# A change to a kernel

A Trainium2 kernel in Tile. Each change is traced through the code before it is run; then its result is given, and at the end why.

## The inputs

From the reference program:

~~~python
D_MODEL = 1024
BATCH = 1
SEQ = 256
DEPTH = 2
D_MIX = D_MODEL
SSD_INNER = D_MIX // 2
SSD_HEAD_DIM = 64
SSD_HEADS = SSD_INNER // SSD_HEAD_DIM
SSD_GROUPS = 2
SSD_STATE = 128
SSD_CONV = 4
SSD_CHUNK = 128
SSD_XBC = SSD_INNER + 2 * SSD_GROUPS * SSD_STATE
POOL_WIDTH = D_MIX // 4
POOL_GROUPS = 4
POOL_GROUP_DIM = POOL_WIDTH // POOL_GROUPS
ATTN_WIDTH = D_MIX - SSD_INNER - POOL_WIDTH
ATTN_HEAD_DIM = 64
ATTN_HEADS = ATTN_WIDTH // ATTN_HEAD_DIM
ROPE_DIM = ATTN_HEAD_DIM // 4
ROPE_THETA = 500000.0
MOBA_BLOCK = 256
MOBA_TOPK = 3
MOBA_QCHUNK = 64
D_FF = 2816
RMS_EPS = 1e-6
OFF_Z = 0
OFF_XBC = OFF_Z + SSD_INNER
OFF_DT = OFF_XBC + SSD_XBC
OFF_POOL = OFF_DT + SSD_HEADS
OFF_Q = OFF_POOL + POOL_WIDTH
OFF_K = OFF_Q + ATTN_WIDTH
OFF_V = OFF_K + ATTN_WIDTH
IN_COLS = OFF_V + ATTN_WIDTH
GRID_W = 64
CTX_LEN = 256
HEAD_DIM = 64
N_HEADS_A = 8
N_KV_A = 2
N_HEADS_B = 8
N_KV_B = 2
G_A = N_HEADS_A // N_KV_A
G_B = N_HEADS_B // N_KV_B
QA = N_HEADS_A * HEAD_DIM
def setup_inputs(seed=0):
    out = dict(first_inputs(seed))
    for name, value in second_inputs(seed + 1).items():
        if name != "x":
            out[name + "_2"] = value
    return out
def setup_inputs(seed=0):
    import zlib
    import numpy as np
    out = dict(_drawn_inputs(seed))
    spreads = {}
    factors = {'conv_b': 4.274,
     'ctx_2': 6.201,
     'ada_b_2': 4.182,
     'norm1_g_2': 3.318,
     'norm2_g_2': 3.616,
     'qnorm_a_2': 8.0,
     'knorm_a_2': 8.0,
     'qnorm_b_2': 8.0,
     'knorm_b_2': 8.0,
     'sink_b_2': 8.0}
    for name, (base, spread) in spreads.items():
        noise = np.random.default_rng([zlib.crc32(name.encode()), seed]).standard_normal(out[name].shape)
        drawn = base * np.exp(spread * noise) if base else spread * noise
        out[name] = jnp.asarray(drawn.astype(out[name].dtype))
    for name, factor in factors.items():
        out[name] = (out[name] * factor).astype(out[name].dtype)
    return out
~~~

## The kernel

This version passes the check below. Parts that the changes do not touch are left out, as marked.

~~~python
from contextlib import ExitStack
import numpy as np
import concourse.bass as bass
import concourse.tile as tile
from concourse import mybir
from concourse._compat import with_exitstack
F32 = mybir.dt.float32
F32R = mybir.dt.float32r
BF16 = mybir.dt.bfloat16
I32 = mybir.dt.int32
AF = mybir.ActivationFunctionType
OP = mybir.AluOpType
AX = mybir.AxisListType
PSUM = bass.MemoryType.PSUM
T = 256
D = 1024
DFF = 2816
DFE = 3584
NE = 8
EPS = 1e-6
NEG = -1e30
RAW_BUFS = 5
WT_BUFS = 7
HOT = 30
CAP = 3
STEPS = 99
ACC_BUFS = 5
MOE_AHEAD = 5
TAIL = 7
def _cols(*ranges):
    return np.concatenate([np.arange(a, b) for a, b in ranges])
def _chunked(name, idx, n_k, widths):
    out, c0 = [], 0
    for w in widths:
        nk = 2048 // w
        out.append([(name, idx, k0, nk, c0, w, None) for k0 in range(0, n_k, nk)])
        c0 += w
    return out
def _ff(gate, up, down, idx, dff):
    n = dff // 512
    widths = [512] * n + ([dff - 512 * n] if dff % 512 else [])
    out = []
    for a, b in zip(_chunked(gate, idx, 8, widths), _chunked(up, idx, 8, widths)):
        out += a + b
    out += _chunked(down, idx, dff // 128, [1024])[0]
    return out
_MIX_COLS = [_cols((1800, 2312)), _cols((1544, 1800), (2312, 2568)), _cols((512, 1024)), _cols((1024, 1536)),
             _cols((0, 512))]
_ATT_COLS = [_cols((512, 640), (1280, 1408), (640, 768), (1408, 1536)), _cols((0, 512)), _cols((768, 1280))]
_CONV_COLS = [_cols((1024, 1536)), _cols((2048, 2560)), _cols((0, 512))] + list(_cols(*[r for i in range(4, 8) for r in (
    (1024 + 128 * i, 1152 + 128 * i), (2048 + 128 * i, 2176 + 128 * i), (128 * i, 128 * i + 128))]).reshape(3, 512))
_OUT_K = [4, 6, 0, 2]
_ADA = [(0, 1, 0), (0, 0, 0), (0, 1, 1), (0, 0, 1), (0, 2, 0), (0, 4, 0), (0, 3, 0), (0, 5, 0),
        (1, 1, 0), (1, 0, 0), (1, 2, 0), (1, 4, 0), (1, 3, 0), (1, 5, 0)]
def _by_cols(name, idx, col_lists):
    return [(name, idx, k0, 4, 0, 512, c) for c in col_lists for k0 in (0, 4)]
# ... lines 57 to 66 left out
    for ff, tiles in block1:
        n = share.pop(0) if ff else 0
        at = [4 + i * (20 if share else 17) // n for i in range(n)]
# ... lines 70 to 83 left out
def _fill(dst, inputs, t):
    name, idx, k0, nk, c0, w, cols = t
    m = inputs[name][idx]
    if name == "attn_w_out_2":
        m = m.reshape(2, 2, 4, 64, D).transpose(0, 2, 1, 3, 4).reshape(D, D)
    m = m[k0 * 128:(k0 + nk) * 128]
    m = m[:, c0:c0 + w] if cols is None else m[:, cols]
    dst.reshape(128, nk, w)[...] = m.reshape(nk, 128, w).transpose(1, 0, 2)
def _pp(v):
    return np.moveaxis(v.reshape(-1, 128), 0, 1)
# ... lines 94 to 111 left out
def _pack_rows(i):
    return {
        "ff1_post0": i["ff1_norm_post"][0], "ff1_post1": i["ff1_norm_post"][1],
        "mix_post0": i["mix_norm_post"][0], "mix_post1": i["mix_norm_post"][1],
        "ff2_post0": i["ff2_norm_post"][0], "ff2_post1": i["ff2_norm_post"][1],
        "n1_0": i["norm1_g_2"][0], "n1_1": i["norm1_g_2"][1],
        "n2_0": i["norm2_g_2"][0], "n2_1": i["norm2_g_2"][1],
        **{f"ada_b{l}{v}": i["ada_b_2"][l][1024 * v:1024 * v + 1024] for l in range(2) for v in range(6)},
    }
def _pack_small(i):
    return {
        "dt_bias0": i["dt_bias"][0], "dt_bias1": i["dt_bias"][1],
        "a_log0": i["a_log"][0], "a_log1": i["a_log"][1],
        "d_skip0": i["d_skip"][0], "d_skip1": i["d_skip"][1],
        "qa": i["qnorm_a_2"][0], "qb": i["qnorm_b_2"][0],
        "ka": i["knorm_a_2"][0], "kb": i["knorm_b_2"][0],
        "sink": i["sink_b_2"][0],
    }
# ... lines 130 to 162 left out
    def whole(parts):
        return {k: np.ascontiguousarray(v, dtype=f) for k, v in parts.items()}
    return whole(out), whole(moe), band.reshape(128, 1088), tri
def _offsets(parts):
    out, o = {}, 0
    for k, v in parts.items():
        w = v.shape[-1]
        out[k] = (o, o + w)
        o += w
    return out
class _Weights:
    def __init__(self, nc, raw_pool, wt_pool, dram, kinds, on_ada=None, start=0):
        self.nc, self.raw_pool, self.wt_pool, self.dram, self.kinds = nc, raw_pool, wt_pool, dram, kinds
        self.on_ada = on_ada
        self.raw, self.parts = {}, []
        self.n_dma = self.n_split = start
        self.half = 0
        self.live = 0
    def load(self, upto):
        while self.n_dma < min(upto, len(self.kinds)):
            t = self.raw_pool.tile([128, 2048], F32, name="raw")
            self.nc.sync.dma_start(t, self.dram[self.n_dma])
            self.raw[self.n_dma] = t
            self.n_dma += 1
    def pump(self, n=1, cap=CAP):
        nc = self.nc
        while n and self.n_split < len(self.kinds):
# ... lines 190 to 196 left out
            else:
                src = raw[:, 1024 * self.half:1024 * self.half + 1024]
                hi = self.wt_pool.tile([128, 1024], F32R, name="whi")
                lo = self.wt_pool.tile([128, 1024], F32R, name="wlo")
# ... lines 201 to 211 left out
    def take(self, w):
        if not self.parts:
            self.pump(cap=WT_BUFS)
        hi, lo = self.parts.pop(0)
        k = 1024 // w
        return hi.rearrange("p (k n) -> p k n", k=k), lo.rearrange("p (k n) -> p k n", k=k)
    def done(self, n=1):
        self.live -= n
@with_exitstack
def decoder_kernel(ctx: ExitStack, tc: tile.TileContext, x, start, ctx_in, weights, pp, rows, small, cc, cm, band, tri, out,
                   kinds, offs, stop=None):
    nc = tc.nc
    V, S, G, PE = nc.vector, nc.scalar, nc.gpsimd, nc.tensor
    const = ctx.enter_context(tc.tile_pool(name="const", bufs=1))
    rawp = ctx.enter_context(tc.tile_pool(name="rawp", bufs=RAW_BUFS))
    wtp = ctx.enter_context(tc.tile_pool(name="wtp", bufs=WT_BUFS))
    keep = ctx.enter_context(tc.tile_pool(name="keep", bufs=1))
    nrm = ctx.enter_context(tc.tile_pool(name="nrm", bufs=1))
    acc = ctx.enter_context(tc.tile_pool(name="acc", bufs=ACC_BUFS, space=PSUM))
    tps = ctx.enter_context(tc.tile_pool(name="tps", bufs=8 - ACC_BUFS, space=PSUM))
    drm = ctx.enter_context(tc.tile_pool(name="drm", bufs=1, space=bass.MemoryType.DRAM))
    h = [keep.tile([128, D], F32, name=f"h{t}") for t in range(2)]
    nc.sync.dma_start(h[0], x[0:128])
    st0 = const.tile([128, 136], F32, name="st0")
    nc.sync.dma_start(st0, start)
    ident = st0[:, 0:128]
    cct = const.tile([128, cc.shape[1]], F32, name="cct")
    ppt = const.tile([128, pp.shape[1]], F32, name="ppt")
    smt = const.tile([128, small.shape[1]], F32, name="smt")
    def P(name):
        a, b = offs["pp"][name]
        return ppt[:, a:b]
    def C(name):
        a, b = offs["cc"][name]
        return cct[:, a:b]
    def SM(name):
        a, b = offs["small"][name]
        return smt[:, a:b]
    half = const.tile([128, 8], F32, name="half")
    V.memset(half, -0.5)
    owners, n_banks = [None] * ACC_BUFS, 0
    def bank(name="acc"):
        nonlocal n_banks
        own = owners[n_banks % ACC_BUFS]
        if own is not None:
            owners[n_banks % ACC_BUFS] = None
            drain(*own)
        t = acc.tile([128, 512], F32, name=name, tag="acc")
        number[id(t)] = n_banks, t
        n_banks += 1
        return t
    number = {}
    def reads(g, tiles, stage=None):
        for t in tiles:
            owners[number.pop(id(t))[0] % ACC_BUFS] = g, stage
        return g
    def tbank(name="tp"):
        return tps.tile([128, 512], F32, name=name, tag="tp")
    def r32(a):
        return a.bitcast(F32)
    def mm3(o, ah, al, bh, bl, start, stop):
        PE.matmul(o, ah, bh, start=start, stop=False)
        PE.matmul(o, ah, bl, start=False, stop=False)
        PE.matmul(o, al, bh, start=False, stop=stop)
    bg = []
    stages = {}
    def advance(g):
        try:
            with tc.high_priority(HOT) if g in fin and HOT else ExitStack():
                next(g)
            stages[g] += 1
            return True
        except StopIteration:
            bg.remove(g)
            del stages[g]
            return False
    def tick(n=1, pump=1):
        for _ in range(n):
            for _ in range(STEPS):
                if bg:
                    advance(bg[0])
            W.pump(pump)
    def add(g):
        bg.append(g)
        stages[g] = 0
        return g
    def drain(g=None, stage=None):
        if g is not None and g not in stages:
            return
        while bg:
            first = bg[0]
            while not (first is g and stage is not None and stages[g] >= stage):
                if not advance(first):
                    break
            if first is g:
                break
    scratch = drm.tile([14, D], F32, name="scratch")
    ada = {"n": 0, "k": 0, "acc": None, "pool": None}
    sil = const.tile([128, 16], F32, name="sil")
    def ada_finish(n, a):
        l, v, _ = _ADA[n]
        pool = ada["pool"]
        b = pool.tile([64, 512], F32, name="adab", tag="adab")
# ... lines 315 to 317 left out
        if v in (1, 4):
            g = pool.tile([64, 512], F32, name="adag", tag="adag")
# ... lines 320 to 337 left out
    def on_ada(raw):
        k = ada["k"]
        if k == 0:
            if ada["open"] is not None:
                drain(ada["open"])
            ada["acc"] = ada["pool"].tile([128, D], F32, name="adaacc", tag="adaacc")
        a = ada["acc"]
# ... lines 345 to 356 left out
    W = _Weights(nc, rawp, wtp, weights, kinds, on_ada)
    masks = const.tile([128, 4, 128], F32R, name="masks")
# ... lines 359 to 365 left out
    def square(a, ss, scale):
        w = a.shape[-1]
        junk = nrm.tile([128, 512], BF16, name="junk", tag="junk")
        S.activation(junk[:, :w], a, AF.Square, scale=scale, accum_out=ss)
    def root(ss, eps, n=1):
        r = nrm.tile([128, 2], F32, name="rs", tag="rs", bufs=4)
        if n == 2:
            V.tensor_scalar(r[:, 0:1], ss[:, 0:1], ss[:, 1:2], eps, OP.add, OP.add)
        else:
            V.tensor_scalar(r[:, 0:1], ss[:, 0:1], eps, None, OP.add)
        G.tensor_tensor(r[:, 1:2], r[:, 0:1], half[:, 0:1], OP.pow)
        return r[:, 1:2]
    def sums():
        return nrm.tile([128, 2], F32, name="ss", tag="ss", bufs=4)
    def turned(xn, xh, xl, t, gain, bias=None):
        for q in range(2):
# ... lines 382 to 393 left out
            else:
                m = nrm.tile([128, 4, 128], F32, name="mod", tag="nt", bufs=2)
# ... lines 396 to 401 left out
    def pre_norm(t, xT, gain, bias=None, src=None, ss=None):
        if src is not None:
            xn = nrm.tile([128, D], F32, name="xn", tag="xn")
# ... lines 405 to 413 left out
        if src is None:
            xn = nrm.tile([128, D], F32, name="xn", tag="xn")
# ... lines 416 to 418 left out
    def residual(t, ps, row, factor=None):
# ... lines 420 to 428 left out
        for j in range(2):
            sl = slice(512 * j, 512 * j + 512)
            m = nrm.tile([128, 512], F32, name="nt", tag="nt", bufs=2)
# ... lines 432 to 441 left out
    def new_xT():
        return tuple(keep.tile([128, 2, 8, 128], F32R, name=n, tag=n) for n in ("xh", "xl"))
    def then(row, factor, gain=None, bias=None, nxt=None):
        new = []
        def next_xT():
            nonlocal xT
            if not new:
                new.append(new_xT())
                xT = new[0]
            return xT
        def finish(t, ps):
            ss = yield from residual(t, ps, row, factor)
            if gain is not None:
                yield from pre_norm(t, next_xT, gain, bias, ss=ss)
            if nxt is not None:
                yield from nxt(t, ss)
        return finish
    def load_row(src, name="row"):
        r = keep.tile([128, D], F32, name=name, tag="row")
        nc.sync.dma_start(r, src.partition_broadcast(128))
        return r
    def row_of(name):
        return rows[offs["rows"][name]]
    def mul_tok(o, x_, k0, w, t, first, last):
        xh, xl = x_
        wh, wl = w
        nk = wh.shape[1]
        for k in range(nk):
            mm3(o, xh[:, t, k0 + k], xl[:, t, k0 + k], wh[:, k], wl[:, k], first and k == 0, last and k == nk - 1)
    def chunk_tok(x_, w, after=None):
        nk = 1024 // w
        ps = [bank() for _ in range(2)]
        for i in range(8 // nk):
            wt = W.take(w)
            for t in range(2):
                mul_tok(ps[t][:, :w], x_, i * nk, wt, t, i == 0, (i + 1) * nk == 8)
                if t == 1:
                    W.done()
                tick()
        return ps
    def pair_head(widths, free_a=True, after_a=None):
        drain(fin[0])
        x_ = xT
        wa, wb = widths
# ... lines 486 to 490 left out
        for t in range(2):
            if t == 1:
                drain(fin[1])
            pa[t] = bank()
            for i in range(na):
# ... lines 496 to 518 left out
    def out_tok(y_, ktiles, n_tail, finish, ready=None):
# ... lines 520 to 522 left out
        def part(i, wt, t):
            for j in range(2):
                js = slice(512 * j, 512 * j + 512)
                mm3(ps[t][j], yh[:, t, ktiles[i]], yl[:, t, ktiles[i]], wt[0][:, 0, js], wt[1][:, 0, js],
                    i == 0, i == n - 1)
        for i in range(n - n_tail):
            if ready and i in ready:
                drain(ready[i])
            wt = W.take(1024)
            for t in range(2):
# ... lines 533 to 535 left out
                tick()
        drain()
        tail = []
        for t in range(2):
# ... lines 540 to 547 left out
    def phase(name, side=None):
        return tc.tile_pool(name=name, bufs=1, side=side, reuse_waits="tile")
    def ff(dff, finish, mid=None):
        nkt = dff // 128
        with phase("hid", "right") as hp, ExitStack() as es:
            hh = hp.tile([128, 2, nkt, 128], F32R, name="hh")
            hl = hp.tile([128, 2, nkt, 128], F32R, name="hl")
            if mid is None:
                ada["pool"] = es.enter_context(phase("adp"))
            with phase("ffp") as fp:
                if mid is not None:
                    ada["pool"] = fp
                hidden_tok(nkt, hh, hl, dff, fp)
                drain()
            if mid is not None:
                mid()
            out_tok((hh, hl), list(range(nkt)), TAIL, finish)
    def hidden_tok(nkt, hh, hl, dff, fp):
        def gates(g, w, a):
            for t in range(2):
                s = fp.tile([128, 512], F32, name="act", tag="act", bufs=4)
                S.activation(s[:, :w], g[t][:, :w], AF.Tanh, scale=0.5)
                a.append(s)
            yield
            for t in range(2):
                V.scalar_tensor_tensor(a[t][:, :w], a[t][:, :w], 1.0, g[t][:, :w], OP.add, OP.mult)
        def hidden(u, w, a):
            for t in range(2):
                V.scalar_tensor_tensor(a[t][:, :w], a[t][:, :w], 0.5, u[t][:, :w], OP.mult, OP.mult)
            yield
        def turn(a, w, k0):
            yield
            n = w // 128
            for t in range(2):
                tp = tbank()
                for j in range(n):
                    PE.transpose(tp[:, 128 * j:128 * j + 128], a[t][:, 128 * j:128 * j + 128], ident)
                tv = tp[:, :w].rearrange("p (k n) -> p k n", k=n)
                o = hh[:, t, k0:k0 + n]
                S.activation(o, tv, AF.Copy)
                V.tensor_sub(hl[:, t, k0:k0 + n], tv, r32(o))
                yield
# ... lines 590 to 603 left out
    def dump(tiles):
        drain()
        for t, a in enumerate(tiles):
            nc.sync.dma_start(out[t * 128:(t + 1) * 128], a)
    def mixer(l, finish):
        nonlocal xT
        with phase("mix") as mp:
            bnd = mp.tile([128, 4, 272], F32, name="bnd")
            nc.sync.dma_start(bnd, band.rearrange("p (g n) -> p g n", g=4))
            yh = mp.tile([128, 2, 8, 128], F32R, name="yh")
            yl = mp.tile([128, 2, 8, 128], F32R, name="yl")
# ... lines 615 to 617 left out
            for t in range(2):
                a = mp.tile([128, 8, 64], F32, name="qk", tag=f"qk{t}")
                S.activation(a, pq[t].rearrange("p (h d) -> p h d", h=8), AF.Copy)
                qk.append(a)
            for t in range(2):
                a = mp.tile([128, 512], F32, name="uv", tag=f"uv{t}")
                S.activation(a, pu[t], AF.Copy)
                uv.append(a)
            def rope():
                for t in range(2):
                    a = qk[t]
                    u = mp.tile([128, 2, 8, 16], F32, name="ro", tag="ro")
                    for i, tab in enumerate(("rope1c", "rope1s")):
                        V.tensor_tensor(u[:, i], a[:, :, 0:16],
                                        C(tab)[:, None, 16 * t:16 * t + 16].to_broadcast([128, 8, 16]), OP.mult)
                    V.tensor_add(a[:, :, 0:8], u[:, 0, :, 0:8], u[:, 1, :, 8:16])
                    V.tensor_add(a[:, :, 8:16], u[:, 0, :, 8:16], u[:, 1, :, 0:8])
                    yield
            def small_weights():
                V.tensor_scalar(cw[:, 0:32], P(f"conv_w{l}"), 0.5, None, OP.mult)
                V.tensor_scalar(cw[:, 32:40], P(f"conv_b{l}"), 0.5, None, OP.mult)
                wd = P(f"w_dt{l}").rearrange("p (k n) -> p k n", k=8)
                V.tensor_copy(wdh, wd)
                V.tensor_sub(wdl, wd, r32(wdh))
                S.activation(an, SM(f"a_log{l}"), AF.Exp)
                V.tensor_scalar(an, an, -1.0, None, OP.mult)
                yield
            cw = mp.tile([128, 40], F32, name="cw")
            wdh = mp.tile([128, 8, 8], F32R, name="wdh")
            wdl = mp.tile([128, 8, 8], F32R, name="wdl")
            an = mp.tile([128, 8], F32, name="an")
            add(small_weights())
            g_rope = add(rope())
            def conv(xp, cv, c):
# ... lines 652 to 659 left out
                th = nrm.tile([128, 4, T], F32, name="th", tag="xn")
# ... lines 661 to 664 left out
            def project_conv(c):
                wts = []
                xp = mp.tile([128, 4, T + 3], F32, name="xp", tag="xp", bufs=2)
                G.memset(xp[:, :, 0:3], 0.0)
                cv = mp.tile([128, 4, T], F32, name="cv", tag=f"cv{c}")
# ... lines 670 to 684 left out
            cx, g_cx = project_conv(0)
            drain(g_rope)
            qkT = mp.tile([128, 4, T], F32, name="qkT", tag="qkT")
            for t in range(2):
# ... lines 689 to 694 left out
            dt = mp.tile([128, 16], F32, name="dt")
            sp = mp.tile([128, 5, 16], F32, name="sp")
            am = mp.tile([128, 16], F32, name="am")
            dT = mp.tile([8, T], F32, name="dT")
# ... lines 699 to 703 left out
            def scores(t):
                nk = 128 * (t + 1)
                banks = [bank() for _ in range(2)]
                views = [ps.rearrange("p (j n) -> p j n", j=2)[:, :, 0:nk] for ps in banks]
                late = masks[:, 2 - t:3].rearrange("p a n -> p (a n)")
                for v in views:
                    PE.matmul(v, identr, late[:, None, :].to_broadcast([128, 2, nk]), start=True, stop=False)
                for hd in range(4):
                    b = 64 * (hd % 2)
                    PE.matmul(views[hd % 2][:, hd // 2], qkT[b:b + 64, hd // 2, 128 * t:128 * t + 128],
                              qkT[b:b + 64, 2 + hd // 2, 0:nk], start=False, stop=hd >= 2, tile_position=(b, 0))
                return views, banks
            def softmax(t, banks):
                nk = 128 * (t + 1)
                if t == 0:
                    p = mp.tile([128, 4, nk], F32, name="p", tag="qk0")
                else:
                    p = nrm.tile([128, 4, nk], F32, name="p", tag="xn")
                pa.append(p)
                mx = mp.tile([128, 4], F32, name="mx", tag="mx", bufs=2)
                sm = mp.tile([128, 4], F32, name="sm", tag="sm", bufs=2)
                for hp in range(2):
                    V.tensor_reduce(mx[:, hp:hp + 3:2], banks[hp], axis=AX.X, op=OP.max)
                V.tensor_scalar(mx, mx, -0.125, None, OP.mult)
                yield
                for hd in range(4):
                    S.activation(p[:, hd], banks[hd % 2][:, hd // 2], AF.Exp, scale=0.125, bias=mx[:, hd:hd + 1],
                                 accum_out=sm[:, hd:hd + 1])
                yield
# ... lines 733 to 755 left out
            sc = [scores(t) for t in range(2)]
            drain(g_cx)
            pa = []
            for t in range(2):
                reads(add(softmax(t, sc[t][0])), sc[t][1], 2)
            def pool():
# ... lines 762 to 771 left out
                mT = nrm.tile([128, 512], F32, name="mT", tag="nt", bufs=2)
# ... lines 773 to 789 left out
            acs = mp.tile([128, 32], F32, name="acs")
            nac = mp.tile([128, 16], F32, name="nac")
            dec = mp.tile([128, 8], F32, name="dec")
            eac = mp.tile([128, 8], F32, name="eac")
            seg = []
            def decays():
# ... lines 796 to 806 left out
                for t in range(2):
                    sg = mp.tile([128, 8, 128], F32, name="seg", tag="xp", bufs=2)
# ... lines 809 to 821 left out
            xdt = [mp.tile([128, 8, 64], F32, name="xdt", tag=f"xdt{t}") for t in range(2)]
            dx = [mp.tile([128, 8, 64], F32, name="dx", tag=f"dx{t}") for t in range(2)]
            bt = mp.tile([128, 2, 128], F32, name="bt")
            dsk = SM(f"d_skip{l}")
            def by_tokens(t):
                tp = tbank()
                for j in range(4):
                    PE.transpose(tp[:, 128 * j:128 * j + 128], cx[:, j, 128 * t:128 * t + 128], ident)
                tv = tp.rearrange("p (h d) -> p h d", h=8)
                V.tensor_tensor(xdt[t], tv, dt[:, 8 * t:8 * t + 8, None].to_broadcast([128, 8, 64]), OP.mult)
                V.tensor_tensor(dx[t], tv, dsk[:, :, None].to_broadcast([128, 8, 64]), OP.mult)
            def within(t):
                ps = tbank()
                for g in range(2):
                    PE.matmul(ps[:, 128 * g:128 * g + 128], cbc[:, g, 128 * t:128 * t + 128],
                              cbc[:, 2 + g, 128 * t:128 * t + 128], start=True, stop=True)
                for g in range(2):
                    V.tensor_tensor(seg[t][:, 4 * g:4 * g + 4], seg[t][:, 4 * g:4 * g + 4],
                                    ps[:, None, 128 * g:128 * g + 128].to_broadcast([128, 4, 128]), OP.mult)
# ... lines 841 to 843 left out
            def turn_p():
                for kt in range(2):
                    a = mp.tile([128, 4, 128 * (2 - kt)], F32, name="pT", tag=("qkT", "qk1")[kt])
                    for t in range(kt, 2):
                        tp = tbank()
                        for hd in range(4):
                            PE.transpose(tp[:, 128 * hd:128 * hd + 128], pa[t][:, hd, 128 * kt:128 * kt + 128], ident)
                        S.activation(a[:, :, 128 * (t - kt):128 * (t - kt) + 128],
                                     tp.rearrange("p (h n) -> p h n", h=4), AF.Copy)
                        yield
                    pT.append(a)
# ... lines 855 to 877 left out
            for t in range(2):
                a = mp.tile([128, 512], F32, name="sz", tag=f"sz{t}")
# ... lines 880 to 882 left out
            def ssd():
# ... lines 884 to 892 left out
                xdd = nrm.tile([128, 8, 64], F32, name="xdd", tag="nt", bufs=2)
# ... lines 894 to 902 left out
                stt = nrm.tile([128, 512], F32, name="stt", tag="nt", bufs=2)
# ... lines 904 to 909 left out
                yo = nrm.tile([128, 8, 64], F32, name="yo", tag="nt", bufs=2)
# ... lines 911 to 916 left out
            def y_diag(t):
                ps = tbank()
                for hd in range(8):
                    PE.matmul(ps[:, 64 * hd:64 * hd + 64], seg[t][:, hd], xdt[t][:, hd], start=True, stop=True)
                V.tensor_add(dx[t], dx[t], ps.rearrange("p (h d) -> p h d", h=8))
            def gate(t):
# ... lines 923 to 940 left out
                yield
            drain(g_dec)
            drain(g_cbc)
            add(turn_p())
            g_val = add(values())
            add(ssd())
            row = load_row(row_of(f"mix_post{l}"))
            drain(g_pool)
            out_tok((yh, yl), [4, 5, 6, 7, 0, 1, 2, 3], 7, finish(row), ready={2: g_val})
    colv = const.tile([128, 8, 8], F32, name="colv")
    def load_cols():
        for j, n in enumerate((0, 1, 2, 3, 5, 6, 8, 9)):
            nc.sync.dma_start(colv[:, j], scratch[n].rearrange("(k p) -> p k", p=128))
    early = ExitStack()
    ctxT = []
    def context():
        cp = early.enter_context(phase("ctxp"))
        ctxT.extend((cp, [cp.tile([128, 2, 8, 128], F32R, name=n, tag=n) for n in ("wide_h", "wide_l")]))
        for t in range(2):
            add(pre_norm(t, lambda: ctxT[1], colv[:, 2], colv[:, 3], src=ctx_in[128 * t:128 * t + 128]))
        drain()
    def attention(finish):
        with phase("att") as ap:
            tab = keep.tile([128, 8, 2, 64], F32, name="tab", tag="row")
            kk = [[ap.tile([128, 512], F32R, name=f"kk{m}{i}") for i in range(2)] for m in range(2)]
            qq = [[ap.tile([128, 4, T], F32R, name=f"qq{m}{i}") for i in range(2)] for m in range(2)]
            vt = ap.tile([128, 4, 256], F32, name="vt")
            def tables():
                for i, (g, r) in enumerate([(g, r) for g in ("qa", "ka", "qb", "kb") for r in ("rope2c", "rope2s")]):
                    V.tensor_tensor(tab[:, i], C(r).rearrange("p (t d) -> p t d", t=2),
                                    SM(g)[:, None, :].to_broadcast([128, 2, 64]), OP.mult)
                    if i % 4 == 3:
                        yield
            def squares(ps, nh, scale, eps):
                w = 64 * nh
                sq = nrm.tile([128, 512], F32, name="hsq", tag="nt", bufs=2)
                S.activation(sq[:, :w], ps, AF.Square, scale=scale)
                ms = ap.tile([128, 2, 8], F32, name="hms", tag="hms", bufs=6)
                V.tensor_reduce(ms[:, 0, :nh], sq[:, :w].rearrange("p (h d) -> p h d", h=nh), axis=AX.X, op=OP.add)
                V.tensor_scalar(ms[:, 0, :nh], ms[:, 0, :nh], eps, None, OP.add)
                G.tensor_tensor(ms[:, 1, :nh], ms[:, 0, :nh], half[:, :nh], OP.pow)
                return ms[:, 1, :nh]
            def keys(ps, kt, t):
                S.activation(vt[:, kt], ps[:, 256:512], AF.Copy)
                r = squares(ps[:, 0:256], 4, 0.125, EPS)
                yield
                a = ap.tile([128, 4, 64], F32, name="ka", tag="ka")
                V.tensor_tensor(a, ps[:, 0:256].rearrange("p (h d) -> p h d", h=4),
                                r[:, :, None].to_broadcast([128, 4, 64]), OP.mult)
                a4 = a.rearrange("p (m h) d -> p m h d", m=2)
                if t is None:
                    for m in range(2):
                        V.tensor_tensor(a4[:, m], a4[:, m], SM(("ka", "kb")[m])[:, None, :].to_broadcast([128, 2, 64]),
                                        OP.mult)
                else:
                    tabs = tab.rearrange("p (m x) t d -> p m x t d", m=2)
                    ct, st = (tabs[:, :, i, t][:, :, None, :].to_broadcast([128, 2, 2, 64]) for i in (2, 3))
                    u = nrm.tile([128, 2, 2, 64], F32, name="ru", tag="nt", bufs=2)
                    V.tensor_tensor(u, a4, st, OP.mult)
                    V.tensor_tensor(a4, a4, ct, OP.mult)
                    for i in range(2):
                        V.tensor_add(a4[:, :, :, i::2], a4[:, :, :, i::2], u[:, :, :, 1 - i::2])
                yield
                tp = tbank()
                for m in range(2):
                    PE.transpose(tp[:, 128 * m:128 * m + 128], a[:, 2 * m:2 * m + 2].rearrange("p h d -> p (h d)"), ident)
                for m in range(2):
                    S.activation(kk[m][0][:, 128 * kt:128 * kt + 128], tp[:, 128 * m:128 * m + 128], AF.Copy)
                for m in range(2):
                    V.tensor_sub(kk[m][1][:, 128 * kt:128 * kt + 128], tp[:, 128 * m:128 * m + 128],
                                 r32(kk[m][0][:, 128 * kt:128 * kt + 128]))
            def queries(ps, m, t):
                a = ap.tile([128, 8, 64], F32, name="qa", tag="qa")
                u = nrm.tile([128, 8, 64], F32, name="ru", tag="nt", bufs=2)
                pv = ps.rearrange("p (h d) -> p h d", h=8)
                V.tensor_tensor(u, pv, tab[:, 4 * m + 1, t][:, None, :].to_broadcast([128, 8, 64]), OP.mult)
                V.tensor_tensor(a, pv, tab[:, 4 * m, t][:, None, :].to_broadcast([128, 8, 64]), OP.mult)
                d = ap.tile([128, 4, 2, 64], F32, name="paired", tag="paired")
                av, uv = (x.rearrange("p (v j) d -> p v j d", v=2) for x in (a, u))
                dv = d.rearrange("p j v d -> p v j d")
                for i in range(2):
                    V.tensor_add(dv[:, :, :, i::2], av[:, :, :, i::2], uv[:, :, :, 1 - i::2])
                qr[m, t] = squares(ps, 8, 1.0, 64 * EPS)
                yield
                tp = tbank()
                for j in range(4):
                    PE.transpose(tp[:, 128 * j:128 * j + 128], d[:, j].rearrange("p v d -> p (v d)"), ident)
                tv = tp.rearrange("p (j n) -> p j n", j=4)
                o = qq[m][0][:, :, 128 * t:128 * t + 128]
                S.activation(o, tv, AF.Copy)
                V.tensor_sub(qq[m][1][:, :, 128 * t:128 * t + 128], tv, r32(o))
            qr = {}
            add(tables())
            pkv, pqa, wkv = pair_head([512, 512], False, lambda t, ps: reads(add(keys(ps, 2 + t, t)), [ps]))
            for t in range(2):
                reads(add(queries(pqa[t], 0, t)), pqa[t:t + 1])
            for t in range(2):
                pc = bank()
                for i in range(4):
                    mul_tok(pc, ctxT[1], 2 * i, wkv[i], t, i == 0, i == 3)
                    if t == 1:
                        W.done()
                    tick()
                reads(add(keys(pc, t, None)), [pc])
            pqb = chunk_tok(xT, 512)
            y_ = tuple(ctxT[0].tile([128, 2, 8, 128], F32R, name=n, tag=n) for n in ("wide_h", "wide_l"))
            for t in range(2):
                reads(add(queries(pqb[t], 1, t)), pqb[t:t + 1])
            def scores(m, j, t):
                banks, live = [bank(), bank()], []
                for n, (a, b) in enumerate(((0, 0), (0, 1), (1, 0))):
                    for v in range(2):
                        vs = slice(64 * v, 64 * v + 64)
                        PE.matmul(banks[v], qq[m][a][vs, j, 128 * t:128 * t + 128], kk[m][b][vs], start=n == 0,
                                  stop=n == 2 and m == 0, tile_position=(64 * v, 0))
                for v, ps in enumerate(banks):
                    if m == 1:
                        o, msk = (ps[:, 384:512], m_hi) if t == 0 else (ps[:, 256:384], m_lo)
                        PE.matmul(o, identr, msk, start=False, stop=True)
                    mx = ap.tile([128, 4], F32, name="amx", tag="amx", bufs=6)
                    V.tensor_reduce(mx[:, 0:1], ps, axis=AX.X, op=OP.max)
                    hd = 4 * v + j
                    r = qr[m, t][:, hd:hd + 1]
                    if m == 1:
                        sk = SM("sink")[:, hd:hd + 1]
                        V.scalar_tensor_tensor(mx[:, 0:1], mx[:, 0:1], r, sk, OP.mult, OP.max)
                        V.tensor_scalar(mx[:, 1:2], mx[:, 0:1], -1.0, None, OP.mult)
                    else:
                        V.tensor_scalar(mx[:, 1:2], mx[:, 0:1], r, -1.0, OP.mult, OP.mult)
                    p = ap.tile([128, 512], F32, name="ap", tag="ap", bufs=4)
                    S.activation(p, ps, AF.Exp, scale=r, bias=mx[:, 1:2], accum_out=mx[:, 2:3])
                    if m == 1:
                        S.activation(mx[:, 3:4], sk, AF.Exp, bias=mx[:, 1:2])
                        V.tensor_add(mx[:, 2:3], mx[:, 2:3], mx[:, 3:4])
                    V.reciprocal(mx[:, 2:3], mx[:, 2:3])
                    live.append((p, mx))
                return live
            def turn(live, t, pts):
                for v, (p, mx) in enumerate(live):
                    G.tensor_scalar(p, p, mx[:, 2:3], 1.0, OP.mult, OP.mult)
                    tp = tbank()
                    for kt in range(4):
                        PE.transpose(tp[:, 128 * kt:128 * kt + 128], p[:, 128 * kt:128 * kt + 128], ident)
                    S.activation(pts[v][:, :, 128 * t:128 * t + 128], tp.rearrange("p (k n) -> p k n", k=4), AF.Copy)
            def values(m, j, pts):
                po = bank()
                for kt in range(4):
                    for n in range(2):
                        c = 128 * m + 64 * n
                        PE.matmul(po[64 * n:64 * n + 64, 0:T], vt[:, kt, c:c + 64], pts[n][:, kt],
                                  start=kt == 0, stop=kt == 3, tile_position=(0, 64 * n))
                pv = po[:, 0:T].rearrange("p (t n) -> p t n", t=2)
                S.activation(y_[0][:, :, 4 * m + j], pv, AF.Copy)
                V.tensor_sub(y_[1][:, :, 4 * m + j], pv, r32(y_[0][:, :, 4 * m + j]))
            units = [(m, j, t) for m in range(2) for j in range(4) for t in range(2)]
            live = scores(*units[0])
            for i, (m, j, t) in enumerate(units):
                ahead = scores(*units[i + 1]) if i + 1 < len(units) else None
                if t == 0:
                    pts = [ap.tile([128, 4, T], F32, name="pt", tag="pt", bufs=2) for _ in range(2)]
                turn(live, t, pts)
                if t == 1:
                    values(m, j, pts)
                live = ahead
                tick()
            row = load_row(scratch[4])
            out_tok(y_, list(range(8)), 7, finish(row))
    def conv_mixer(finish):
        with phase("cvp") as cp:
            yh = cp.tile([128, 2, 8, 128], F32R, name="cyh")
            yl = cp.tile([128, 2, 8, 128], F32R, name="cyl")
            taps = P("conv_w_2")
            row = load_row(scratch[10])
            z4 = cp.tile([128, 4, T + 2], F32, name="z4")
            for i in (0, T + 1):
                G.memset(z4[:, :, i:i + 1], 0.0)
            pc, pu, _ = pair_head([512, 512])
            xh, xl = xT
            def product(t):
                c = cp.tile([128, 512], F32, name="c4", tag="c4", bufs=2)
                S.activation(c, pc[t], AF.Copy)
                V.tensor_mul(c, c, pu[t])
                yield
                tp = tbank()
                for j in range(4):
                    PE.transpose(tp[:, 128 * j:128 * j + 128], c[:, 128 * j:128 * j + 128], ident)
                S.activation(z4[:, :, 128 * t + 1:128 * t + 129], tp.rearrange("p (j n) -> p j n", j=4), AF.Copy)
            for t in range(2):
                reads(add(product(t)), [pc[t], pu[t]])
            def conv(ch, z, pcu, pb):
                if z is None:
                    c = cp.tile([128, T], F32, name="cc", tag="cc", bufs=2)
                    S.activation(c, pcu[:, 0:T], AF.Copy)
                    z = cp.tile([128, T + 2], F32, name="cz", tag="cz", bufs=2)
                    G.memset(z[:, 0:1], 0.0)
                    G.memset(z[:, T + 1:T + 2], 0.0)
                    V.tensor_mul(z[:, 1:T + 1], c, pcu[:, T:2 * T])
                yield
                a = cp.tile([128, T], F32, name="ca", tag="ca", bufs=2)
                V.tensor_scalar(a, z[:, 0:T], taps[:, ch:ch + 1], None, OP.mult)
                for i in (1, 2):
                    V.scalar_tensor_tensor(a, z[:, i:i + T], taps[:, 8 * i + ch:8 * i + ch + 1], a, OP.mult, OP.add)
                V.tensor_mul(a, a, pb)
                av = a.rearrange("p (t n) -> p t n", t=2)
                S.activation(yh[:, :, ch], av, AF.Copy)
                yield
                V.tensor_sub(yl[:, :, ch], av, r32(yh[:, :, ch]))
            wts, col = [], 4
            def block(o):
                nonlocal wts, col
                if col == 4:
                    wts, col = [], 0
                for k in range(8):
                    if col == 0 and k % 2 == 0:
                        wts.append(W.take(512))
                    wh, wl = wts[k // 2]
                    mm3(o, wh[:, k % 2, 128 * col:128 * col + 128], wl[:, k % 2, 128 * col:128 * col + 128],
                        xh[:, :, k], xl[:, :, k], k == 0, k == 7)
                    if col == 3 and k % 2:
# ... lines 1160 to 1177 left out
    def moe(moep):
        mt = moep.tile([128, cm.shape[1]], F32, name="cmt")
        nc.sync.dma_start(mt, cm)
        def M(name):
            a, b = offs["cm"][name]
            return mt[:, a:b]
        hh = [moep.tile([128, D], F32R, name=f"mh{t}") for t in range(2)]
        hl = [moep.tile([128, D], F32R, name=f"ml{t}") for t in range(2)]
        gate = moep.tile([128, 2, 8], F32, name="gate")
        mask = moep.tile([128, 2, 8], F32, name="mask")
        rank = moep.tile([128, 2, 8], F32, name="rank")
        rt = P("router").rearrange("p (k n) -> p k n", k=8)
        rh = moep.tile([128, 8, 8], F32R, name="rh")
        rl = moep.tile([128, 8, 8], F32R, name="rl")
# ... lines 1192 to 1194 left out
        def prep(t, ss, pool):
            nonlocal xT
            if t == 0:
                xT = new_xT()
                for i in range(2):
                    mrow.append(pool.tile([128, D], F32, name="mrow", tag=f"mrow{i}"))
# ... lines 1201 to 1204 left out
            a = nrm.tile([128, D], F32, name="h2", tag="xn")
# ... lines 1206 to 1222 left out
            lg = moep.tile([128, 8], F32, name="lg", tag="lg", bufs=2)
            V.tensor_copy(lg, ps[:, 0:8])
            gt = moep.tile([128, 8, 8], F32, name="gt", tag="gt")
            eq = moep.tile([128, 8, 8], F32, name="eq", tag="eq")
# ... lines 1227 to 1231 left out
            place = moep.tile([128, 8], F32, name="place", tag="place")
            V.tensor_reduce(place, gt, axis=AX.X, op=OP.add)
            V.tensor_scalar(mask[:, t], place, 1.5, None, OP.is_lt)
            m1 = moep.tile([128, 2], F32, name="m1", tag="m1", bufs=2)
# ... lines 1236 to 1244 left out
        def experts(pool, stream, base, row, head=None):
# ... lines 1246 to 1248 left out
            if base:
                rk = pool.tile([128, 2, 8], F32, name="rk")
# ... lines 1251 to 1253 left out
            def step():
                if bg:
                    advance(bg[0])
                stream.pump(1, MOE_AHEAD)
            def gather(e):
                p = [pool.tile([128, 128], F32R, name="oneh", tag=f"oneh{t}", bufs=2) for t in range(2)]
# ... lines 1260 to 1278 left out
                oneh[e] = pool.tile([128, T], F32R, name="onehT", tag="onehT", bufs=2)
                S.activation(oneh[e], tp[:, 0:256], AF.Copy)
                picks[e] = p
            def gates(g, a):
                s = pool.tile([128, 512], F32, name="mact", tag="mact", bufs=3)
                a.append(s)
                S.activation(s, g, AF.Tanh, scale=0.5)
                yield
                V.scalar_tensor_tensor(s, s, 1.0, g, OP.add, OP.mult)
            def hidden(u, a, fh, fl, k0):
                s = a[0]
                V.scalar_tensor_tensor(s, s, 0.5, u, OP.mult, OP.mult)
                yield
                tp = tbank()
                for j in range(4):
                    PE.transpose(tp[:, 128 * j:128 * j + 128], s[:, 128 * j:128 * j + 128], ident)
                tv = tp.rearrange("p (k n) -> p k n", k=4)
                S.activation(fh[:, k0:k0 + 4], tv, AF.Copy)
                V.tensor_sub(fl[:, k0:k0 + 4], tv, r32(fh[:, k0:k0 + 4]))
            def put_back(e, po):
                ys = []
                for j in range(2):
                    m = nrm.tile([128, 512], F32, name="ym", tag="nt", bufs=2)
                    V.tensor_mul(m, po[j], row[:, 512 * j:512 * j + 512])
                    a = pool.tile([128, 512], F32R, name="yeh", tag="yeh", bufs=2)
                    b = pool.tile([128, 512], F32R, name="yel", tag="yel", bufs=2)
# ... lines 1305 to 1308 left out
                yield
                pt = oneh.pop(e)
                for t in range(2):
                    for j in range(2):
                        ps = tbank()
                        for n in range(2):
                            PE.matmul(ps, pt[:, 128 * t:128 * t + 128], ys[j][n], start=n == 0, stop=n == 1)
                        o = h[t][:, 512 * j:512 * j + 512]
                        V.scalar_tensor_tensor(o, ps, gate[:, t, e:e + 1], o, OP.mult, OP.add)
                        yield
            def first_hidden(fh, fl):
                a = []
                for g, u in zip(*head):
                    s = pool.tile([128, 512], F32, name="mact", tag="mact", bufs=3)
# ... lines 1323 to 1334 left out
            add(gather(0))
            drain()
            for e in range(NE):
                c = e % 2
                fh = pool.tile([128, nkt, 128], F32R, name="fh", tag="fh")
                fl = pool.tile([128, nkt, 128], F32R, name="fl", tag="fl")
# ... lines 1341 to 1357 left out
                for i in range(nkt):
                    if i == 8:
                        drain(last)
                        if e + 1 < NE:
                            add(gather(e + 1))
# ... lines 1363 to 1367 left out
                    step()
                drain()
                reads(add(put_back(e, po)), po, 2)
            drain()
        def run():
            drain()
            ps = tbank()
            for t in range(2):
# ... lines 1376 to 1381 left out
            most = moep.tile([1, 2], F32, name="most")
            V.tensor_reduce(most[:, 0:1], ps[0:1, 16:24], axis=AX.X, op=OP.max)
            mosti = moep.tile([1, 1], I32, name="mosti")
# ... lines 1385 to 1401 left out
    tr = nrm.tile([128, 256], F32, name="tr", tag="nt", bufs=2)
# ... lines 1403 to 1406 left out
    st = nrm.tile([128, 16], F32, name="silt")
# ... lines 1408 to 1411 left out
    for l in range(2):
        row = load_row(row_of(f"ff1_post{l}"))
# ... lines 1414 to 1417 left out
        if stop == f"mix_{l}":
            return dump(h)
        drain(fin[1])
        row = load_row(row_of(f"ff2_post{l}"))
        if l == 0:
# ... lines 1423 to 1432 left out
    row = load_row(scratch[7])
# ... lines 1434 to 1464 left out
def _build(nc, arrays, kinds, offs, **kw):
    args = {k: nc.dram_tensor(f"in_{k}_dram", a.shape, F32, kind="ExternalInput").ap() for k, a in arrays.items()}
    out = nc.dram_tensor("out_0_dram", (T, D), F32, kind="ExternalOutput").ap()
    with tile.TileContext(nc) as tc:
        decoder_kernel(tc, *args.values(), out, kinds, offs, **kw)
def kernel(**inputs):
    import concourse.bacc as _bacc
    from concourse.bass_utils import run_bass_kernel_spmd as _run
    nc = _bacc.Bacc("TRN2", target_bir_lowering=False, num_devices=1)
    arrays, kinds, offs = _arrays(inputs)
    _build(nc, arrays, kinds, offs)
    r = _run(nc, [{f"in_{k}_dram": a for k, a in arrays.items()}], core_ids=[0])
    return r.results[0]["out_0_dram"].reshape(1, T, D)
~~~

## The check

Each version is built for the chip and then run in the instruction-level simulator with its race detector on. The run must end, and the outputs must be finite and agree with the reference within bounds. A version can fail by a data race, a semaphore race, a deadlock, NaN or inf, wrong values, a read of memory that it has not written, or a refusal by the build. The simulator fills memory that was never written with NaN and refuses most reads of bytes that still belong to an earlier tile. Tile gives a tile its slot at its first write; tiles of one tag take their slots in the order in which the code first writes them, while other ready work may be reordered; a deadlock over slots is found when the kernel is built. The race detector takes semaphore waits and drains, with what follows from them, as order. Queue order serves between TensorE's matmuls and transposes, except in the row-tile case below; on another engine it does not order a compute instruction's write after an earlier compute instruction's read, whatever the distance. It also counts as data races, when nothing orders them, two engines on one PSUM bank and 32-partition quadrant, reads included; two matmuls from different row tiles of one tiling mode into one bank and quadrant; and two Pool instructions in which different Q7 cores both read or both write the same 16 partitions, the cores being counted from each operand's start partition. A wait on an engine's compute instruction covers its earlier compute instructions. Most reads of SBUF or PSUM bytes last written under another tensor's name are refused, padding included.

## Change 1, to the kernel above

~~~diff
--- before.py
+++ after.py
@@ -1010,12 +1010,13 @@
                     V.tensor_sub(kk[m][1][:, 128 * kt:128 * kt + 128], tp[:, 128 * m:128 * m + 128],
                                  r32(kk[m][0][:, 128 * kt:128 * kt + 128]))
             def queries(ps, m, t):
-                a = ap.tile([128, 8, 64], F32, name="qa", tag="qa")
+                ad = ap.tile([128, 2, 8, 64], F32, name="qa", tag="pt", bufs=2)
+                a, d = ad[:, 0], ad[:, 1]
                 u = nrm.tile([128, 8, 64], F32, name="ru", tag="nt", bufs=2)
                 pv = ps.rearrange("p (h d) -> p h d", h=8)
                 V.tensor_tensor(u, pv, tab[:, 4 * m + 1, t][:, None, :].to_broadcast([128, 8, 64]), OP.mult)
                 V.tensor_tensor(a, pv, tab[:, 4 * m, t][:, None, :].to_broadcast([128, 8, 64]), OP.mult)
-                d = ap.tile([128, 4, 2, 64], F32, name="paired", tag="paired")
+                d = d.rearrange("p (j v) d -> p j v d", v=2)
                 av, uv = (x.rearrange("p (v j) d -> p v j d", v=2) for x in (a, u))
                 dv = d.rearrange("p j v d -> p v j d")
                 for i in range(2):
@@ -1057,7 +1058,7 @@
                     if m == 1:
                         o, msk = (ps[:, 384:512], m_hi) if t == 0 else (ps[:, 256:384], m_lo)
                         PE.matmul(o, identr, msk, start=False, stop=True)
-                    mx = ap.tile([128, 4], F32, name="amx", tag="amx", bufs=6)
+                    mx = ap.tile([128, 4], F32, name="amx", tag="amx", bufs=8)
                     V.tensor_reduce(mx[:, 0:1], ps, axis=AX.X, op=OP.max)
                     hd = 4 * v + j
                     r = qr[m, t][:, hd:hd + 1]
@@ -1067,7 +1068,7 @@
                         V.tensor_scalar(mx[:, 1:2], mx[:, 0:1], -1.0, None, OP.mult)
                     else:
                         V.tensor_scalar(mx[:, 1:2], mx[:, 0:1], r, -1.0, OP.mult, OP.mult)
-                    p = ap.tile([128, 512], F32, name="ap", tag="ap", bufs=4)
+                    p = ap.tile([128, 512], F32, name="ap", tag="ap", bufs=6)
                     S.activation(p, ps, AF.Exp, scale=r, bias=mx[:, 1:2], accum_out=mx[:, 2:3])
                     if m == 1:
                         S.activation(mx[:, 3:4], sk, AF.Exp, bias=mx[:, 1:2])
~~~

### Trace

1. The diff, in order.
   - In `queries`, `a` (tag "qa") and `d` (tag "paired"), 2048 bytes per partition each, become halves of `ad`, `[128, 2, 8, 64]` F32, 4096 bytes, tag "pt", bufs 2. That tag already holds the attention `pts` tiles, `[128, 4, 256]` F32, also 4096 bytes.
   - `d` becomes `ad[:, 1]` viewed as `[128, 4, 2, 64]`.
   - "amx" goes from 6 to 8 slots.
   - "ap" goes from 4 to 6 slots of 2048 bytes.

2. Space in pool `ap`: "qa" and "paired" leave, −4096; "ap" gains 2 × 2048 = +4096; "amx" gains two tiles of 16 bytes, padded to 32, +64. "pt" keeps 2 × 4096. Growth is 64 bytes, too small to pursue.

3. Shapes and writers. `ad[:, 0]` is `[128, 8, 64]`, as `a` was. `d.rearrange("p (j v) d -> p j v d", v=2)` splits 8 into 4 × 2, as before. The `V.tensor_add` pair with `i::2` fills every element of `d` before the transposes read `d[:, j]`. Vector writes SBUF F32, which is legal. Nothing is read unwritten here.

4. The extra slots of "ap" and "amx" only relax waits: `live` and `ahead` hold 2 tiles each of `p`, 4 at once, and 6 cover that. This closes on the counts.

5. Question: in what order are "pt" tiles first written? `queries(pqa[0])` and `queries(pqa[1])` are added before the context loop, whose `tick()` calls each advance `bg[0]` up to 99 times. So ad(0,0) and ad(0,1) are emitted early. The eight ticks in `chunk_tok(xT, 512)` empty the rest of `bg`.

6. Number the two `pqb` banks n and n+1. After `chunk_tok`, `reads(add(queries(pqb[t], 1, t)), ...)` queues two generators and ticks nothing. `scores(*units[0])` takes n+2 and n+3, whose owners are older generators, already finished. At i = 0, `scores(*units[1])` takes n+4 and n+5. Since (n+5) % 5 equals n % 5, `bank` runs `drain(*own)` for queries(1,0), which is emitted whole. `drain` breaks at `if first is g`, so queries(1,1) stays queued.

7. Still at i = 0, `t == 0` makes two `pts`, and `turn(live, 0, pts)` writes the left half of each. `values` is not called, because t is 0. Then `tick()` emits queries(1,1) to its end. The "pt" order is therefore ad(0,0), ad(0,1), ad(1,0), pts[0], pts[1], ad(1,1), and later the pts of j = 1.

8. Slots: ad(0,0) takes A, ad(0,1) B, ad(1,0) A or B as they free, and pts[0] and pts[1] then hold both. ad(1,1) needs a slot at its first write, `V.tensor_tensor(a, pv, ...)`. The last readers of pts[0] and pts[1] are the matmuls in `values(0, 0, pts)`, emitted at i = 1. Those read `pts[n][:, kt]` across all T columns, so they need the right halves, which `turn(live, 1, pts)` writes at i = 1.

9. Can i = 1 run ahead of the stalled queries(1,1)? Other ready work may move, but tag "tp" binds them. queries(1,1) calls `tp = tbank()` and transposes `d`, the other half of ad(1,1). The `tp` tiles of `turn` at i = 1 are written later in the code, and tiles of one tag are first written in code order. So `turn` at i = 1 cannot write its `tp` before queries(1,1) does, even though that pool has 3 banks.

10. The cycle: ad(1,1) waits for the release of pts; that waits for `values(0, 0, pts)`; that waits for the right halves from `turn` at i = 1; those wait for its `tp`; that follows the `tp` of queries(1,1); and that needs `d` in ad(1,1). No edge depends on timing. Before the change `a` and `d` had tags of their own, so the first edge did not exist.

11. The accumulators may add a second knot: pqb[1] in bank n+1 stays held until `a` has read it, while the next scores take n+6. If slots come from a free pool, n+6 may use another bank, so this one is only possible. Step 10 does not need it.

12. The i = 15 trip and later pts tiles are never reached. The views, writers and space closed; what remains is one certain cycle over the slots of "pt" and "tp", forecast to be found while the kernel is built, before any value is computed.

Verdict before the run: it deadlocks (chance of passing: 4 in 100).

### Result

The version deadlocked.

~~~text
DeadlockException: Deadlock detected!
Tile row_9791 (needed by I-9792, InstDMACopy from kernel.py::461) is waiting for a slot of tag 'row' (without tag= or offset=, a tile's tag is its name) of pool 'keep' (bufs=1); all of that tag's slots are held by tab_8597.
Tile whi_9865 (needed by I-9867, InstActivation from kernel.py::201) is waiting for a slot of tag 'whi' (without tag= or offset=, a tile's tag is its name) of pool 'wtp' (bufs=7); all of that tag's slots are held by whi_9001, whi_9017, whi_9035, whi_9809, whi_9833, whi_9843, whi_9855.
Tile raw_9869 (needed by I-9870, InstDMACopy from kernel.py::184) is waiting for a slot of tag 'raw' (without tag= or offset=, a tile's tag is its name) of pool 'rawp' (bufs=5); all of that tag's slots are held by raw_8939, raw_8987, raw_9021, raw_9813, raw_9847.
Tile qa_9116 (needed by I-9119, InstTensorTensor from kernel.py::1018) is waiting for a slot of tag 'pt' of pool 'att' (bufs=2); all of that tag's slots are held by pt_9100, pt_9101.
If the tiles on a line above must be live at the same time, raise bufs= for their tag or give some of them another tag.
  line 1476, in kernel: _build(nc, arrays, kinds, offs)
  line 1469, in _build: with tile.TileContext(nc) as tc:
~~~

## Trying a fix

Step 10 found it: `qa_9116` is ad(1,1), waiting on tag 'pt', whose two slots `pt_9100` and `pt_9101` hold. The unread `tab_8597` blocks `row_9791`. Both `queries(pqb[t], 1, t)` must be written before the first `pts`; a drain supplies that order without more space.

~~~diff
--- before.py
+++ after.py
@@ -1096,4 +1096,5 @@
             units = [(m, j, t) for m in range(2) for j in range(4) for t in range(2)]
             live = scores(*units[0])
+            drain()
             for i, (m, j, t) in enumerate(units):
                 ahead = scores(*units[i + 1]) if i + 1 < len(units) else None
~~~

The order of "pt" becomes ad(0,0), ad(0,1), ad(1,0), ad(1,1), pts[0], pts[1]. Every `ad` has its readers emitted before the next holder of its slot, and each `pts` pair ends in `values` before the next pair. "tp", "nt" and "hms" keep orders without a return edge. The views and writers were sound. What remains is the 64 bytes of growth in `ap`, or a fault that the deadlock hid. Chance of passing: 88 in 100.

The patched version passed the check.

The run confirms that the order of first writes was the fault and that the 64 bytes fit; the patched version was not run on a chip. The patch cures the fault and keeps the shared tag, giving up `queries(1,1)` behind the first `turn`. "unread `tab_8597`" is false: earlier `keys` and `queries` read it, and the stalled `queries(1,1)` has still to read it.

## Why change 1 failed

The deciding rule comes from the check's text: tiles of one tag are first written in the order of the code, whatever else is reordered. It orders both "pt" and "tp". The message lists the "pt" wait, while the `tp` link follows from that rule. Before the change, the separate tags "qa" and "paired" protected these lines, since no `pts` tile could hold their slots.

On a chip. The build stops while the instructions are being ordered, so no program exists and nothing reaches a chip.

The trace in hindsight. Steps 7 to 10 decided it, and the passing run bears them out. The bank count in step 6 recounts: n+5 and n fall on one owner, and `drain` stops after queries(1,0).

Step 12 is false: "The i = 15 trip and later pts tiles are never reached". The Python loop traces all 16 trips; only the ordering stalls, and the message even names `row_9791`, whose `load_row` comes after the loop.

Step 11's accumulator doubt is not supported: no line of the message names tag "acc". Step 5 assumed that `pump`, partly left out, does nothing to `bg`.

To carry over. When a tile in a queued generator is moved to a tag that the foreground also uses, work out which generators are still queued when the foreground first writes that tag, and whether its tiles can be released without work that the code writes after the queued generator.
